# A change to a kernel

A Trainium2 kernel in raw Bass. Each change is traced through the code before it is run; then its result is given, and at the end why.

## The inputs

From the reference program:

~~~python
D_MODEL = 1024
BATCH = 1
SEQ = 512
DEPTH = 2
EPS = 1e-6
NEG_INF = -1e30
RET_HEADS = 4
RET_DK = 128
RET_DV = 128
RET_CHUNK = 128
RET_ROPE_BASE = 10000.0
SG_GROUPS = 4
SG_DIM = 128
SG_CHUNK = 128
DIL_PAIRS = ((128, 1), (512, 4), (2048, 16))
DIL_HEADS = 4
DIL_HD = 128
DIL_BLOCK = 128
N_DIL = 3
RET_KW = RET_HEADS * RET_DK
RET_W = RET_HEADS * RET_DV
SG_W = SG_GROUPS * SG_DIM
DIL_W = DIL_HEADS * DIL_HD
BRANCH_W = 512
N_BRANCH = 3
D_FF = ((8 * D_MODEL + 3 * 256 - 1) // (3 * 256)) * 256
IN_SPLITS = (RET_KW, RET_KW, RET_W, RET_W, SG_W, SG_W,
             N_DIL * DIL_W, N_DIL * DIL_W, N_DIL * DIL_W, N_BRANCH * D_MODEL)
N_IN = 10752
kernel_name = "hybrid_retention_gmlp_dilated_attention_trunk"
_drawn_inputs = setup_inputs
def setup_inputs(seed: int = 0) -> dict:
    key = jax.random.key(seed)
    ks = jax.random.split(key, 16)
    f32 = jnp.float32
    nrm = lambda k, shape: jax.random.normal(k, shape, f32)
    x = nrm(ks[0], (BATCH, SEQ, D_MODEL))
    g_mix = 1.0 + 0.02 * nrm(ks[1], (DEPTH, D_MODEL))
    w_in = nrm(ks[2], (DEPTH, D_MODEL, N_IN)) * D_MODEL ** -0.5
    ret_norm_g = 1.0 + 0.02 * nrm(ks[3], (DEPTH, RET_W))
    sg_ln_g = 1.0 + 0.02 * nrm(ks[4], (DEPTH, SG_W))
    sg_ln_b = 0.02 * nrm(ks[5], (DEPTH, SG_W))
    sg_w = nrm(ks[6], (DEPTH, SG_GROUPS, SG_CHUNK, SG_CHUNK)) * SG_CHUNK ** -0.5
    sg_b = 1.0 + 0.02 * nrm(ks[7], (DEPTH, SG_GROUPS, SG_CHUNK))
    dil_q_norm_g = 1.0 + 0.02 * nrm(ks[8], (DEPTH, DIL_HD))
    dil_k_norm_g = 1.0 + 0.02 * nrm(ks[9], (DEPTH, DIL_HD))
    w_branch = nrm(ks[10], (DEPTH, N_BRANCH, BRANCH_W, D_MODEL)) * BRANCH_W ** -0.5
    w_o = nrm(ks[11], (DEPTH, D_MODEL, D_MODEL)) * D_MODEL ** -0.5
    g_ffn = 1.0 + 0.02 * nrm(ks[12], (DEPTH, D_MODEL))
    w_gate_up = nrm(ks[13], (DEPTH, D_MODEL, 2 * D_FF)) * D_MODEL ** -0.5
    w_down = nrm(ks[14], (DEPTH, D_FF, D_MODEL)) * D_FF ** -0.5
    return {"x": x, "g_mix": g_mix, "w_in": w_in, "ret_norm_g": ret_norm_g,
            "sg_ln_g": sg_ln_g, "sg_ln_b": sg_ln_b, "sg_w": sg_w, "sg_b": sg_b,
            "dil_q_norm_g": dil_q_norm_g, "dil_k_norm_g": dil_k_norm_g,
            "w_branch": w_branch, "w_o": w_o, "g_ffn": g_ffn,
            "w_gate_up": w_gate_up, "w_down": w_down}
def setup_inputs(seed=0):
    import zlib
    import numpy as np
    out = dict(_drawn_inputs(seed))
    spreads = {}
    factors = {'ret_norm_g': 6.644,
     'sg_ln_g': 8.0,
     'sg_ln_b': 7.469,
     'sg_b': 5.884,
     'dil_q_norm_g': 8.0,
     'dil_k_norm_g': 8.0,
     'g_ffn': 2.948}
    for name, (base, spread) in spreads.items():
        noise = np.random.default_rng([zlib.crc32(name.encode()), seed]).standard_normal(out[name].shape)
        drawn = base * np.exp(spread * noise) if base else spread * noise
        out[name] = jnp.asarray(drawn.astype(out[name].dtype))
    for name, factor in factors.items():
        out[name] = (out[name] * factor).astype(out[name].dtype)
    return out
~~~

## The kernel

This version passes the check below. Parts that the changes do not touch are left out, as marked.

~~~python
from contextlib import ExitStack
import numpy as np
import concourse.bass as bass
from concourse import mybir
P = 128
D_MODEL = 1024
SEQ = 512
DEPTH = 2
EPS = 1e-6
HEADS = 4
N_GROUP = 3
# ... lines 12 to 18 stand in the diff
SCALE = float(P) ** -0.5
RAW_SLOTS = 3
PART_SLOTS = 3
# ... lines 22 to 27 left out
def tiles_of_layer():
# ... lines 29 to 38 left out
        return out
    t += gated(2)
    t += [("sv", c) for c in range(HEADS)] + [("su", c) for c in range(HEADS)]
# ... lines 42 to 63 stand in the diff
SLOT_BEFORE = [next((u for u in range(s - 1, -1, -1) if PART_SLOT[u] == PART_SLOT[s]), SLABS - PART_SLOTS + s)
               for s in range(SLABS)]
SPLIT_AHEAD = 2
SECOND_SLAB_AT = 4
PROJECTION_EVENTS = []
# ... lines 69 to 72 left out
PHASES = 4
assert DILATIONS[0] == (P, 1) and SEQ == PHASES * P
assert all(d % PHASES == 0 and w >= SEQ for w, d in DILATIONS[1:])
SCORE_BLOCKS = [(0, b, kb) for b in range(BLK) for kb in range(max(b - 1, 0), b + 1)]
# ... lines 77 to 83 left out
        g, b, _ = SCORE_BLOCKS[n]
# ... lines 85 to 92 left out
def schedule():
    pre = {i: [] for i in range(len(TILES))}
    post = {i: [] for i in range(len(TILES))}
# ... lines 96 to 134 left out
    for n in range(KT):
        post[AT["proj", 1, n]] += [("high", "m", n), ("low", "m", n)]
        for tile, which in ((AT["wo", n], 1), (AT["down", 1, n], "next")):
            post[tile] += [("high", "h", which, n), ("low", "h", which, n), ("square", "n", which, n)]
            if n > 0:
# ... lines 140 to 148 stand in the diff
    steps, split = [], SPLIT_AHEAD
    for i in range(len(TILES)):
# ... lines 151 to 175 left out
STEPS = schedule()
def keys(kind, *starts):
    return [s[1:] for s in STEPS if s[0] == kind and (not starts or s[1] in starts)]
class Signal:
    def __init__(self, sem, events, ahead=()):
        self.sem = sem
# ... lines 182 to 186 left out
    def at(self, base, *key):
        if "next" in key:
            key = key[1:] if key[0] == "next" else tuple(0 if k == "next" else k for k in key)
            return base + STRIDE + self.number[key]
        return base + self.number[key]
# ... lines 192 to 195 left out
S_USERS = []
for _s in STEPS:
    if _s[0] in ("scores", "rscore", "mix"):
        S_USERS.append(_s)
SQ_KEYS = keys("square")
SCALED_TILES = [t for t in TILES if t[0] in SCALED_ROLES]
# ... lines 202 to 209 stand in the diff
        def signal(name, events, ahead=()):
            return Signal(ctx.enter_context(nc.semaphore(name)), events, ahead)
        raw = sb("raw", [P, RAW_SLOTS, 8, P])
        w_high = sb("w_high", [P, PART_SLOTS, 8, P], F32R)
        w_low = sb("w_low", [P, PART_SLOTS, 8, P], F32R)
# ... lines 215 to 224 stand in the diff
        scaled = sb("scaled", [P, 2, SEQ])
        norm_rstd = sb("norm_rstd", [P, SEQ])
        decay_sb = sb("decay_sb", [P, SEQ])
# ... lines 228 to 230 left out
        ident = sb("identity", [P, P])
        ones = sb("ones", [P, P])
# ... lines 233 to 239 stand in the diff
        gqk = sb("gqk", [P, 1])
        first_gain = sb("first_gain", [P, KT])
# ... lines 242 to 247 left out
        pairs = sb("pairs", [P, 2, 2, BLK, 2])
# ... lines 249 to 267 left out
        gates = [work[:, 17 + n, :] for n in range(2)]
# ... lines 269 to 273 left out
        RS_OFF = [m * SEQ - P * m * (m - 1) // 2 for m in range(BLK)]
        psum = [ctx.enter_context(nc.psum_tensor(f"bank{i}", [P, SEQ], F32)) for i in range(8)]
        main_bank, score_bank, turn_bank = psum[0:2], psum[2:4], psum[4:6]
# ... lines 277 to 281 left out
        part_low_w = signal("weight_low_ready", keys("split_low"), split_ahead)
        tile_done = signal("slab_used_tile_done", PROJECTION_EVENTS)
        slab_used = Signal(tile_done.sem, PROJECTION_EVENTS)
        for i, bs in enumerate(BLOCKS):
# ... lines 286 to 292 stand in the diff
        stat_done = signal("stat_done", keys("stat"))
        rstd_kept = signal("norm_rstd_kept", keys("keep_rstd"))
        std_ready = signal("std_ready", keys("rstd"))
# ... lines 296 to 301 left out
        product = signal("product_ready", PROD_KEYS)
        h_ahead = [("h", 0, n) for n in range(KT)]
        high_ready = signal("high_ready", keys("high"), h_ahead)
        low_ready = signal("low_ready", keys("low"), h_ahead)
# ... lines 306 to 310 left out
        score_taken = signal("score_taken", [u for u in S_USERS])
# ... lines 312 to 315 left out
        shift_exp_ready = signal("shift_exp_ready", keys("weigh"))
        probs_ready = signal("probs_ready", keys("weigh"))
        probs_turned = signal("probs_turned", keys("ptrans"))
        probsT_stored = signal("probsT_stored", keys("ptrans"))
        pv_done = signal("pv_done", keys("pv"))
        ret_done = signal("ret_done", keys("rpv"))
        ret_copied = signal("ret_copied", keys("ocopy"))
        ln_var = signal("ln_var_ready", [()])
# ... lines 324 to 329 stand in the diff
        tables_loaded = ctx.enter_context(nc.semaphore("tables_loaded"))
        consts_set = ctx.enter_context(nc.semaphore("consts_set"))
        vec_loaded = ctx.enter_context(nc.semaphore("vec_loaded"))
        spatial_loaded = ctx.enter_context(nc.semaphore("spatial_loaded"))
        pairs_written = ctx.enter_context(nc.semaphore("pairs_written"))
        pairs_swapped = ctx.enter_context(nc.semaphore("pairs_swapped"))
# ... lines 336 to 344 left out
        def in_turn(stored):
            return stored.rearrange("p (a t) -> p t a", a=2)
# ... lines 347 to 379 left out
        def fill_up(eng, sig):
            eng.sem_inc(sig.sem, STRIDE - sig.ahead - sig.count)
        def close(eng, base, sigs):
            for sig in sigs:
                eng.wait_ge(sig.sem, base + sig.ahead + sig.count)
                fill_up(eng, sig)
        def parts(key):
# ... lines 387 to 412 stand in the diff
                    vec_loaded, 16)
            def load_spatial(layer):
                sp.dma_start(sgw[:, :, :], spatial[bass.ds(layer, 1)].rearrange("a p g n -> (a p) g n")).then_inc(
                    spatial_loaded, 16)
                sp.dma_start(row[:, :, :].rearrange("p r n -> p (r n)"),
                             rows[bass.ds(layer, 1)].rearrange("a r n -> (a r n)").partition_broadcast(P)).then_inc(
# ... lines 419 to 423 left out
            def behind(tile):
                return max(b[0] for b in BLOCKS[AT[tile]]) + RAW_SLOTS
# ... lines 426 to 436 left out
            def read_pairs(base, h):
                sp.wait_ge(pairs_written, 32 * (base // STRIDE * HEADS + h + 1))
                sp.dma_start(other[:, 1, :, :], pairs_dram[h, 0].rearrange("(p r) q -> p r q", r=PHASES)).then_inc(
                    pairs_swapped, 16)
                sp.dma_start(other[:, 0, :, :], pairs_dram[h, 1].rearrange("(b p) q -> p b q", p=P)).then_inc(
                    pairs_swapped, 16)
# ... lines 443 to 456 stand in the diff
            for layer in range(DEPTH):
                base = layer * STRIDE
                sp.wait_ge(low_ready.sem, low_ready.at(base, "h", 0, KT - 1))
                load_vecs(layer)
                for s in range(RAW_SLOTS, SLABS + RAW_SLOTS):
                    slot = (s if s < SLABS else s - SLABS) % RAW_SLOTS
# ... lines 463 to 465 left out
                        read_pairs(base, swap_at[s - 1])
                    before = s - RAW_SLOTS if s < SLABS else max(u for u in range(SLABS) if u % RAW_SLOTS == slot)
# ... lines 468 to 478 stand in the diff
                sp.wait_ge(vec_loaded, base + 16)
                sp.sem_inc(vec_loaded, STRIDE - 16)
                sp.wait_ge(decay_loaded, base + 16 * HEADS)
                sp.sem_inc(decay_loaded, STRIDE - 16 * HEADS)
            for n in range(KT):
                sp.wait_ge(tile_stored.sem, tile_stored.at((DEPTH - 1) * STRIDE, AT["down", 1, n]))
                sp.dma_start(out[:, n, :], xT[:, n, :]).then_inc(out_stored, 16)
            for s in range(RAW_SLOTS):
                sp.wait_ge(raw_loaded[s].sem, DEPTH * STRIDE + 16)
            sp.wait_ge(spatial_loaded, DEPTH * STRIDE + 32)
            sp.wait_ge(out_stored, 16 * KT)
        @block.tensor
        def _(pe):
            pe.wait_ge(consts_set, 4)
# ... lines 493 to 502 stand in the diff
                        pe.wait_ge(part_low_w.sem, part_low_w.at(base, s))
                    key, (hi, lo) = input_tile(i, k)
                    if key not in seen_inputs:
                        seen_inputs.add(key)
                        pe.wait_ge(low_ready.sem, low_ready.at(base, *key))
                    wh, wl = w_high[:, PART_SLOT[s], place, :], w_low[:, PART_SLOT[s], place, :]
                    matmul(o[:, :], wh, in_turn(hi), n == 0, False)
                    matmul(o[:, :], wh, in_turn(lo), False, False)
                    last = matmul(o[:, :], wl, in_turn(hi), False, n == len(blocks) - 1)
# ... lines 512 to 630 left out
        def _(act):
# ... lines 632 to 655 left out
            for base in range(0, DEPTH * STRIDE, STRIDE):
                for kind, *key in STEPS:
                    key = tuple(key)
                    if kind == "split_high":
# ... lines 660 to 666 stand in the diff
                        act.activation(sqrt_out[:, :], eps[:, :], ACT.Sqrt).then_inc(sqrt_loaded.sem, 1)
# ... lines 668 to 673 stand in the diff
                        src = scaled[:, SCALED_TILES.index(t) % 2, :]
                        if t[0] == "sv":
                            dst, func = src, ACT.Gelu_apprx_tanh
                        elif t[0] == "rg":
                            if t[1] > 1:
                                act.wait_ge(product.sem, product.at(base, "yr", t[1] - 2))
                            dst, func = ret_g[t[1] % 2], ACT.Silu
                        elif t[0] == "su":
                            dst, func = sg_u[t[1]], ACT.Gelu_apprx_tanh
                        else:
                            n = GATE_TILES.index(i)
                            dst, func = gates[n % 2], ACT.Sigmoid if t[0] == "gate" else ACT.Silu
# ... lines 686 to 726 left out
                    elif kind == "high":
                        if key[0] == "h":
                            tile = AT["wo", key[2]] if key[1] == 1 else AT["down", 1, key[2]]
                            act.wait_ge(tile_stored.sem, tile_stored.at(base, tile))
# ... lines 731 to 733 left out
                            act.wait_ge(pv_done.sem, pv_done.at(base, key[1], N_GROUP - 1))
                            src = out_bank[:, :]
# ... lines 736 to 742 stand in the diff
                        if key[0] == "v":
                            dst = v_tok[key[2]]
                        elif key[0] == "rv":
                            dst = ret_v[:, :, :]
                        else:
                            dst = sg_v[:, :, key[1] * P:(key[1] + 1) * P]
                        act.activation(dst, src, ACT.Copy).then_inc(v_stored.sem, 1)
                    elif kind == "expo":
                        h, step = key
# ... lines 752 to 779 left out
        def _(dve):
# ... lines 781 to 802 left out
            for base in range(0, DEPTH * STRIDE, STRIDE):
                chained = [0]
                def chain(ins):
                    ins.then_inc(vector_chain, 1)
                    chained[0] += 1
                    dve.wait_ge(vector_chain, base + chained[0])
                def product_slot(key):
                    n = PROD_KEYS.index(key)
                    if n >= 2:
                        dve.wait_ge(low_ready.sem, low_ready.at(base, *PROD_KEYS[n - 2]))
                    return prod[:, n % 2, :]
                tmp_read = []
                def tmp_free():
                    if tmp_read:
                        sig, key = tmp_read[-1]
                        dve.wait_ge(sig.sem, sig.at(base, *key))
                for kind, *key in STEPS:
# ... lines 820 to 822 left out
                    elif kind == "fill_split":
                        close(dve, base, [part_low_w])
# ... lines 825 to 831 stand in the diff
                    elif kind == "sumsq":
                        sum_squares(dve, base, *key[1:])
                    elif kind == "keep_rstd":
                        w, = key
                        dve.wait_ge(bcast_done.sem, bcast_done.at(base, "n", w))
                        dve.tensor_copy(norm_rstd[:, :], turn_bank[T_USERS.index(("bcast", "n", w)) % 2][:, :]).then_inc(
                            rstd_kept.sem, 1)
                        dve.wait_ge(rstd_kept.sem, rstd_kept.at(base, w))
                        if w == 0:
                            dve.wait_ge(vec_loaded, base + 16)
                            chain(dve.tensor_tensor(gqk[:, :], vec[:, 20:21], vec[:, 21:22], ALU.mult))
# ... lines 843 to 850 stand in the diff
                                u = SCALED_TILES[n - 2]
                                if u[0] in ("rq", "rk"):
# ... lines 853 to 881 left out
                        else:
                            g = AT["fgate", t[1], t[2]]
                            dve.wait_ge(activated.sem, activated.at(base, g))
                            dst = product_slot(("f", t[1], t[2]))
                            tmp_free()
                            tmp_read.append((tile_stored, (i,)))
                            chain(dve.tensor_tensor(tmp[:, :], src, norm_rstd[:, :], ALU.mult))
# ... lines 889 to 894 stand in the diff
                        dve.wait_ge(tile_stored.sem, tile_stored.at(base, AT[key]))
                        tmp_free()
                        dve.tensor_tensor(dst, src, rot[:, 0, :], ALU.mult)
# ... lines 898 to 901 left out
                    elif kind == "low":
                        dve.wait_ge(high_ready.sem, high_ready.at(base, *key))
                        hi, lo = parts(key)
                        if key[0] == "h":
# ... lines 906 to 911 stand in the diff
                        if key[0] == "cq":
                            if key[1] > 0:
# ... lines 914 to 920 left out
                    elif kind == "split_sq":
                        dve.wait_ge(sq_high_ready.sem, sq_high_ready.at(base, *key))
                        high, low = square_parts(key)
# ... lines 924 to 1023 left out
                    elif kind == "mix":
                        g, = key
                        dve.wait_ge(scored.sem, scored.at(base, "mix", g))
# ... lines 1027 to 1031 left out
                        ins = dve.tensor_tensor(tmp[:, :].rearrange("p (b n) -> p b n", b=BLK), src,
                                                row[:, 2:3, g * P:(g + 1) * P].broadcast_to([P, BLK, P]), ALU.add)
                        ins.then_inc(score_taken.sem, 1)
                        dve.wait_ge(score_taken.sem, score_taken.at(base, "mix", g))
# ... lines 1036 to 1038 left out
def _columns():
    ka, va, ga, ub, vb = 512, 1024, 1536, 2048, 2560
    qc = 3072
    kc, vc, gates = qc + 1536, qc + 3072, qc + 4608
    def of(t):
        if t[0] in "qkv":
            return {"q": qc, "k": kc, "v": vc}[t[0]] + t[2] * 512 + t[1] * P
        if t[0] == "gate":
            return gates + t[1] * D_MODEL + t[2] * P
        return {"rq": 0, "rk": ka, "rv": va, "rg": ga, "su": ub, "sv": vb}[t[0]] + t[1] * P
# ... lines 1049 to 1071 stand in the diff
    half = P // 2
    inv = (f(1.0) / (f(ROPE_BASE) ** (np.arange(half, dtype=f) / f(half)))).astype(f)
    ang = (np.arange(SEQ, dtype=f)[:, None] * inv[None, :]).astype(f)
    cos, sin = np.cos(ang).T.astype(f), np.sin(ang).T.astype(f)
    rotation = np.stack([np.concatenate([cos, cos]), np.concatenate([sin, -sin])], axis=1)
    log_g = np.log1p(-(2.0 ** (-5.0 - np.arange(HEADS))))
    dist = np.arange(SEQ)[None, :] - np.arange(P)[:, None]
    decay = np.where(dist[None] >= 0, np.exp(log_g[:, None, None] * np.maximum(dist, 0)) * SCALE, 0.0).astype(f)
    q, k = np.arange(P)[:, None], np.arange(P)[None, :]
    causal = k <= q
    blocks = [(q + P - k) <= DILATIONS[0][0], causal] + [causal & ((q - k) % (d // PHASES) == 0) for _, d in DILATIONS[2:]]
    masks = [np.where(b, 0.0, NEG) for b in blocks] + [np.where(q <= k, 1.0, 0.0)]
    masks = (np.stack(masks, axis=1).astype(f).view(np.uint32) >> 16).astype(np.uint16)
    return rotation.astype(f), decay, masks, np.eye(P, dtype=f)
def kernel(x, g_mix, w_in, ret_norm_g, sg_ln_g, sg_ln_b, sg_w, sg_b, dil_q_norm_g, dil_k_norm_g, w_branch, w_o,
# ... lines 1087 to 1093 left out
    rotation, decay, masks, ident = _constants()
# ... lines 1095 to 1106 left out
    nc = bacc.Bacc("TRN2", target_bir_lowering=False, num_devices=1)
    aps = [nc.dram_tensor(name, a.shape, mybir.dt.from_np(a.dtype), kind="ExternalInput").ap()
# ... lines 1109 to 1115 stand in the diff
~~~

## The check

Each version is built for the chip and then run in the instruction-level simulator with its race detector on. The run must end, and the outputs must be finite and agree with the reference within bounds. A version can fail by a data race, a semaphore race, a deadlock, NaN or inf, wrong values, a read of memory that it has not written, or a refusal by the build. The simulator fills memory that was never written with NaN and refuses most reads of bytes that still belong to an earlier tile.

## Change 1, to the kernel above

~~~diff
--- before.py
+++ after.py
@@ -12,7 +12,10 @@
 D_FF = 2816
 KT = D_MODEL // P
 BLK = SEQ // P
-FF_HALF = D_FF // P // 2
+FF_BLOCKS = (12, 10)
+PLAIN_PAIRS = 2
+PAIRS = D_FF // P // 2
+QUICK_UNITS = range(PLAIN_PAIRS, PAIRS)
 DILATIONS = ((128, 1), (512, 4), (2048, 16))
 ROPE_BASE = 10000.0
 NEG = -1e30
@@ -42,22 +45,43 @@
     t += gated(0) + gated(1)
     t += [("wo", n) for n in range(KT)]
     for half in range(2):
-        for j in range(FF_HALF):
-            t += [("fgate", half, j), ("fup", half, j)]
+        if half == 0:
+            for j in range(2 * PLAIN_PAIRS):
+                t += [("fgate", 0, j), ("fup", 0, j)]
+        for u in QUICK_UNITS:
+            if (2 * u >= FF_BLOCKS[0]) == (half == 1):
+                t += [("quick", u, step) for step in range(7)]
         t += [("down", half, n) for n in range(KT)]
     return t
+QUICK = (("a11", "b11"), ("s2", "t2"), ("a12", "b21"), ("s1", "t1"), ("s3", "t3"), ("s4", "b22"), ("a22", "t4"))
+A11B11, S2T2, A12B21, S1T1, S3T3, S4B22, A22T4 = range(7)
+ONTO = {A12B21: A11B11, S4B22: S1T1}
+BY_SCALAR = (A11B11, A12B21, S1T1)
+SUMS = ("t1", "t2", "t3", "t4")
 TILES = tiles_of_layer()
 AT = {t: i for i, t in enumerate(TILES)}
 def blocks_of_tiles():
     out, n = [], 0
     for t in TILES:
-        k = 4 if t[0] == "proj" else FF_HALF if t[0] == "down" else KT
+        k = 4 if t[0] == "proj" else FF_BLOCKS[t[1]] if t[0] == "down" else KT
         out.append([((n + i) // 8, (n + i) % 8, i) for i in range(k)])
         n += k
     assert n % 8 == 0
     return out, n // 8
 BLOCKS, SLABS = blocks_of_tiles()
 STRIDE = 16 * SLABS
+def sources():
+    row, out = 0, {}
+    for i, bs in enumerate(BLOCKS):
+        t = TILES[i]
+        for s in sorted({b[0] for b in bs}):
+            if s not in out:
+                if t[0] == "quick" and QUICK[t[2]][1] in SUMS:
+                    out[s] = (t[1], QUICK[t[2]][1])
+                else:
+                    out[s], row = row, row + 1
+    return out, row, {u: row + n for n, u in enumerate(QUICK_UNITS)}, row + len(QUICK_UNITS)
+SOURCE, _, B12_ROW, HOST_ROWS = sources()
 FIRST_USE = {s: min(i for i, b in enumerate(BLOCKS) if any(x[0] == s for x in b)) for s in range(SLABS)}
 LAST_BLOCK = {b[0]: (i, b) for i, bs in enumerate(BLOCKS) for b in bs}
 PART_SLOT = [s % PART_SLOTS for s in range(SLABS - PART_SLOTS)] + list(range(PART_SLOTS))
@@ -140,9 +164,20 @@
                 post[tile] += [("sumsq", "n", which, n)]
             if n == KT - 1:
                 pre[tile] += [("load_sqrt",)]
-    for half in range(2):
-        for j in range(FF_HALF):
-            post[AT["fup", half, j]] += [("high", "f", half, j), ("low", "f", half, j)]
+    for j in range(2 * PLAIN_PAIRS):
+        post[AT["fup", 0, j]] += [("high", "f", 0, j), ("low", "f", 0, j)]
+    for u in QUICK_UNITS:
+        post[AT["quick", u, S4B22]] += [("high", "f1", u), ("low", "f1", u)]
+        post[AT["quick", u, A22T4]] += [("second", u), ("high", "f2", u), ("low", "f2", u)]
+    post[AT["fup", 0, 0]] += [("normed", n) for n in range(4)]
+    post[AT["fgate", 0, 1]] += [("normed", n) for n in range(4, KT)]
+    post[AT["fup", 0, 1]] += [("part_high", "a11"), ("part_low", "a11"), ("input_sum", "s1")]
+    post[AT["fgate", 0, 2]] += [("input_sum", "s2"), ("part_high", "s2"), ("part_low", "s2")]
+    post[AT["fup", 0, 2]] += [("part_high", "s1"), ("part_low", "s1"), ("input_sum", "s3")]
+    post[AT["fgate", 0, 3]] += [("part_high", "s3"), ("part_low", "s3"), ("input_sum", "s4"), ("part_high", "s4"),
+                                ("part_low", "s4")]
+    post[AT["fup", 0, 3]] = [("part_high", "a12"), ("part_low", "a12")] + post[AT["fup", 0, 3]]
+    post[AT["quick", PLAIN_PAIRS, A11B11]] += [("part_high", "a22"), ("part_low", "a22")]
     post[AT["down", 1, KT - 2]] += [("fill_split",), ("split_high", "next", 0), ("split_low", "next", 0)]
     pre[AT["down", 1, KT - 1]] += [("split_high", "next", 1), ("split_low", "next", 1)]
     pre[AT["down", 1, 0]] = [("fill_ahead",)] + pre[AT["down", 1, 0]]
@@ -202,8 +237,10 @@
 STAT_GROUPS = keys("rstd")
 ROW_KEYS = keys("rowstat")
 PROD_KEYS = [s[1:] for s in STEPS if s[0] == "high" and s[1] not in ("yc", "h")]
+BY_VECTOR = [s[1:] for s in STEPS if s[0] == "evac" and not (TILES[s[1]][0] == "quick" and TILES[s[1]][2] in BY_SCALAR)]
+BY_SCALAR_KEYS = [s[1:] for s in STEPS if s[0] == "evac" and s[1:] not in BY_VECTOR]
 GATE_TILES = [i for i, t in enumerate(TILES) if t[0] in ("gate", "fgate")]
-def build(nc, x_in, weights, gain_first, vecs, spatial, rows, rotation, decay, masks, ident_in, pairs_dram, out):
+def build(nc, x_in, weights, sums_dram, gain_first, vecs, spatial, rows, rotation, decay, masks, ident_in, pairs_dram, out):
     with ExitStack() as ctx:
         def sb(name, shape, dt=F32):
             return ctx.enter_context(nc.sbuf_tensor(name, shape, dt))
@@ -215,10 +252,25 @@
         xT = sb("xT", [P, KT, SEQ])
         h_high = sb("h_high", [P, KT, SEQ], F32R)
         h_low = sb("h_low", [P, KT, SEQ], F32R)
+        def over(name, offset, shape, dt):
+            return nc.alloc_sbuf_tensor_at(name, shape, dt, offset=offset)
+        row_bytes = 4 * SEQ
+        in_high_at = nc.sbuf_base
         in_high = sb("in_high", [P, 12, SEQ], F32R)
+        in_low_at = nc.sbuf_base
         in_low = sb("in_low", [P, 12, SEQ], F32R)
+        normed = over("normed", in_high_at + 4 * row_bytes, [P, KT, 4, P], F32)
+        input_sum = over("input_sum", in_low_at + 4 * row_bytes, [P, 2, 4, 2 * P], F32)
+        work_at = nc.sbuf_base
         work = sb("work", [P, 19, SEQ])
-        ret_v = sb("ret_v", [P, BLK, P])
+        s_high = over("s_high", work_at, [P, 4, 4, 2 * P], F32R)
+        s_low = over("s_low", work_at + 8 * row_bytes, [P, 4, 4, 2 * P], F32R)
+        turned_at = nc.sbuf_base
+        turned = sb("turned", [P, 4, SEQ])
+        ret_v = turned[:, 3, :].rearrange("p (b e) -> p b e", b=BLK)
+        row = turned[:, 0:3, :]
+        a11_high = over("a11_high", turned_at, [P, 4, 2 * P], F32R)
+        a11_low = over("a11_low", turned_at + 2 * row_bytes, [P, 4, 2 * P], F32R)
         tmp = sb("tmp", [P, SEQ])
         prod = sb("prod", [P, 2, SEQ])
         sq = sb("sq", [P, 2, SEQ])
@@ -233,7 +285,6 @@
         ones_r = sb("ones_r", [P, P], F32R)
         vec = sb("vec", [P, 22])
         sgw = sb("sgw", [P, HEADS, P])
-        row = sb("row", [P, 3, SEQ])
         eps = sb("eps", [P, 1])
         eps_q = sb("eps_q", [P, 1])
         sqrt_out = sb("sqrt_out", [P, 1])
@@ -286,7 +337,13 @@
             for s in {b[0] for b in bs}:
                 if LAST_BLOCK[s] == (i, bs[-1]):
                     slab_used.number["slab", s] = tile_done.number[i,]
-        tile_stored = signal("tile_stored", keys("evac"))
+        tile_stored = signal("tile_stored", BY_VECTOR)
+        bank_copied = signal("bank_copied", BY_SCALAR_KEYS)
+        second_gate = signal("second_gate_ready", keys("second"))
+        normed_ready = signal("normed_ready", keys("normed"))
+        input_summed = signal("input_summed", keys("input_sum"))
+        part_high = signal("part_high_ready", keys("part_high"))
+        part_low = signal("part_low_ready", keys("part_low"))
         activated = signal("activated", [k for k in keys("evac") if TILES[k[0]][0] in ACTIVATED_ROLES])
         squared = signal("squared", keys("square"), [("n", 0, n) for n in range(KT)])
         summed = signal("squares_summed", keys("sumsq"), [("n", 0, n) for n in range(1, KT)])
@@ -324,6 +381,7 @@
         ln_std = signal("ln_std_ready", [()])
         sqrt_loaded = signal("sqrt_loaded", [(i,) for i in range(len(keys("load_sqrt")))])
         ln_done = signal("ln_done", keys("ln"))
+        weights_summed = ctx.enter_context(nc.semaphore("weights_summed"))
         vector_chain = ctx.enter_context(nc.semaphore("vector_chain"))
         ident_loaded = ctx.enter_context(nc.semaphore("ident_loaded"))
         first_gain_loaded = ctx.enter_context(nc.semaphore("first_gain_loaded"))
@@ -387,26 +445,95 @@
             kind = key[0]
             if kind == "h":
                 return h_high[:, key[2], :], h_low[:, key[2], :]
+            if kind in ("f1", "f2"):
+                slot, at = 2 * key[1] % FF_BLOCKS[0], 2 * P * (kind == "f2")
+                return in_high[:, slot:slot + 2, at:at + 2 * P], in_low[:, slot:slot + 2, at:at + 2 * P]
             n = {"yc": 0, "ys": 0, "yr": 4, "m": 4, "f": 0}[kind] + key[-1]
             return in_high[:, n, :], in_low[:, n, :]
         def input_tile(i, k):
             t = TILES[i]
             key = {"proj": lambda: ({2: "yc", 0: "yr", 1: "ys"}[t[1]], k),
-                   "wo": lambda: ("m", k), "down": lambda: ("f", t[1], k)}.get(
+                   "wo": lambda: ("m", k),
+                   "down": lambda: ("f", 0, k) if FF_BLOCKS[0] * t[1] + k < 2 * PLAIN_PAIRS else
+                   ("f2", (FF_BLOCKS[0] * t[1] + k) // 2)}.get(
                 t[0], lambda: ("h", 1 if t[0] in ("fgate", "fup") else 0, k))()
+            if t[0] == "down":
+                return key, (in_high[:, k, :], in_low[:, k, :])
             return key, parts(key)
+        def quarter(name):
+            i, k = int(name[1]) - 1, int(name[2]) - 1
+            return normed[:, 4 * k:4 * k + 4, :, :].rearrange("p k (r i) q -> p k i r q", i=2)[:, :, i, :, :]
+        def as_quarter(stored):
+            return stored.rearrange("p k (r q) -> p k r q", r=2)
+        def input_source(name):
+            if name[0] == "a":
+                return quarter(name)
+            return {"s1": as_quarter(input_sum[:, 0, :, :]), "s2": as_quarter(input_sum[:, 1, :, :]),
+                    "s3": quarter("a21"), "s4": quarter("a11")}[name]
+        def input_parts(name):
+            if name == "a11":
+                return a11_high[:, :, :], a11_low[:, :, :]
+            if name[0] == "a":
+                n = 0 if name == "a12" else 2
+                return tuple(h[:, n:n + 2, :].rearrange("p a (b n) -> p (a b) n", b=2) for h in (h_high, h_low))
+            n = int(name[1]) - 1
+            return s_high[:, n, :, :], s_low[:, n, :, :]
+        kept_first, kept_s1t1, sum2, sum3 = sq[:, 0, :], sq[:, 1, :], scaled[:, 0, :], scaled[:, 1, :]
+        first_gate = gates[0]
+        def bank_of(base, i):
+            return main_bank[(base // STRIDE * len(TILES) + i) % 2]
+        def wait_evacuated(eng, base, i):
+            if (i,) in BY_SCALAR_KEYS:
+                eng.wait_ge(bank_copied.sem, bank_copied.at(base, i))
+            else:
+                eng.wait_ge(tile_stored.sem, tile_stored.at(base, i))
         def sum_squares(eng, base, w, n):
             eng.wait_ge(squared.sem, squared.at(base, "n", w, n))
             if n > 1:
                 eng.wait_ge(summed.sem, summed.at(base, "n", w, n - 1))
             eng.tensor_tensor(ssq, sq[:, 0, :] if n == 1 else ssq, sq[:, n % 2, :], ALU.add).then_inc(summed.sem, 1)
         block = ctx.enter_context(nc.Block())
+        @block.gpsimd
+        def _(pool):
+            started = [0]
+            def sum_weights(dst, src, add):
+                if add:
+                    pool.dma_start(dst, src, accum_op=ALU.add, max_dma_last_dim=8 * P * 4).then_inc(weights_summed, 16)
+                else:
+                    pool.dma_start(dst, src).then_inc(weights_summed, 16)
+                started[0] += 1
+            for layer in range(DEPTH):
+                for n, u in enumerate(QUICK_UNITS):
+                    first = AT["quick", u, 0]
+                    b11, b21, b22 = (weights[layer * HOST_ROWS + SOURCE[BLOCKS[first + step][0][0]]]
+                                     for step in (A11B11, A12B21, S4B22))
+                    b12 = weights[layer * HOST_ROWS + B12_ROW[u]]
+                    t1, t2, t3, t4 = (sums_dram[layer, n, w] for w in range(4))
+                    sum_weights(t1, b11, False)
+                    sum_weights(t3, b22, False)
+                    pool.wait_ge(weights_summed, 16 * started[0])
+                    sum_weights(t1, b12, True)
+                    sum_weights(t3, b12, True)
+                    pool.wait_ge(weights_summed, 16 * started[0])
+                    sum_weights(t2, t1, False)
+                    pool.wait_ge(weights_summed, 16 * started[0])
+                    sum_weights(t2, b22, True)
+                    pool.wait_ge(weights_summed, 16 * started[0])
+                    sum_weights(t4, t2, False)
+                    pool.wait_ge(weights_summed, 16 * started[0])
+                    sum_weights(t4, b21, True)
+                    pool.wait_ge(weights_summed, 16 * started[0])
         @block.sync
         def _(sp):
-            def load(base, s, row_of):
-                slot = s % RAW_SLOTS
-                sp.dma_start(raw[:, slot, :, :].rearrange("p a n -> p (a n)"),
-                             weights[bass.ds(row_of, 1)].rearrange("a p n -> (a p) n")).then_inc(
+            def load(layer, s):
+                slot, source = s % RAW_SLOTS, SOURCE[s]
+                if isinstance(source, tuple):
+                    n = source[0] - PLAIN_PAIRS
+                    sp.wait_ge(weights_summed, 16 * 8 * (layer * len(QUICK_UNITS) + n + 1))
+                    source = sums_dram[layer, n, SUMS.index(source[1])]
+                else:
+                    source = weights[layer * HOST_ROWS + source]
+                sp.dma_start(raw[:, slot, :, :].rearrange("p a n -> p (a n)"), source).then_inc(
                     raw_loaded[slot].sem, 16)
             def load_vecs(layer):
                 sp.dma_start(vec[:, :], vecs[bass.ds(layer, 1)].rearrange("a p n -> (a p) n")).then_inc(
@@ -443,14 +570,14 @@
             decay_at = {behind(("k", 1, 0)): 0} | {load_behind("rscore", h - 1, BLK - 1): h
                                                     for h in range(1, HEADS)}
             sp.dma_start(first_gain[:, :], gain_first).then_inc(first_gain_loaded, 16)
-            load(0, 0, 0)
+            load(0, 0)
             for n in range(KT):
                 sp.dma_start(xT[:, n, :], x_in[:, n, :]).then_inc(x_loaded[n], 16)
                 if n == SECOND_SLAB_AT:
-                    load(0, 1, 1)
+                    load(0, 1)
             sp.dma_start(ident[:, :], ident_in).then_inc(ident_loaded, 16)
             for s in range(SPLIT_AHEAD, RAW_SLOTS):
-                load(0, s, s)
+                load(0, s)
             sp.dma_start(mask_bits[:, :, :], masks).then_inc(tables_loaded, 16)
             sp.dma_start(rot[:, :, :], rotation).then_inc(tables_loaded, 16)
             load_spatial(0)
@@ -468,11 +595,11 @@
                     sp.wait_ge(part_low_w.sem, part_low_w.at(base, before))
                     if s >= SLABS:
                         fill_up(sp, raw_loaded[slot])
-                    load(base, slot if s >= SLABS else s, layer * SLABS + s)
+                    load(layer + s // SLABS, s % SLABS)
                     if s in decay_at:
                         load_decay(base, decay_at[s])
-                    if s == behind(("proj", 1, 0)):
-                        sp.wait_ge(score_taken.sem, score_taken.at(base, "mix", HEADS - 1))
+                    if s == behind(("down", 1, 0)):
+                        sp.wait_ge(tile_done.sem, tile_done.at(base, AT["quick", PAIRS - 1, A22T4]))
                         sp.wait_ge(spatial_loaded, base + 32)
                         sp.sem_inc(spatial_loaded, STRIDE - 32)
                         load_spatial(layer + 1)
@@ -493,10 +620,30 @@
             def matmul(o, w, m, start, stop):
                 return pe.matmul(o, w, m, start=start, stop=stop)
             seen_inputs = set()
+            def quick(base, i, o):
+                _, u, step = TILES[i]
+                slot = PART_SLOT[BLOCKS[i][0][0]]
+                high, low = input_parts(QUICK[step][0])
+                if u == PLAIN_PAIRS:
+                    pe.wait_ge(part_low.sem, part_low.at(base, QUICK[step][0]))
+                pe.wait_ge(part_low_w.sem, part_low_w.at(base, BLOCKS[i][0][0]))
+                for k in range(4):
+                    hi, lo = in_turn(high[:, k, :]), in_turn(low[:, k, :])
+                    for c in range(2):
+                        part = o[:, c * 2 * P:(c + 1) * 2 * P]
+                        wh, wl = w_high[:, slot, 2 * k + c, :], w_low[:, slot, 2 * k + c, :]
+                        onto = step in ONTO
+                        pe.matmul(part, wh, hi, start=k + c == 0 and not onto, stop=False, skip_group_check=onto)
+                        pe.matmul(part, wh, lo, start=False, stop=False, skip_group_check=onto)
+                        last = pe.matmul(part, wl, hi, start=False, stop=k == 3 and c == 1, skip_group_check=onto)
+                last.then_inc(tile_done.sem, 1)
             def main(base, i, first, end):
                 if i >= 2 and first == 0:
-                    pe.wait_ge(tile_stored.sem, tile_stored.at(base, i - 2))
-                o, blocks = main_bank[i % 2], BLOCKS[i]
+                    wait_evacuated(pe, base, i - 2)
+                o, blocks = bank_of(base, i), BLOCKS[i]
+                if TILES[i][0] == "quick":
+                    quick(base, i, o)
+                    return
                 for n in range(first, end):
                     s, place, k = blocks[n]
                     if FIRST_USE[s] == i and (n == 0 or blocks[n - 1][0] != s):
@@ -660,7 +807,7 @@
                         split(base, *key)
                     elif kind == "fill_ahead":
                         close(act, base, [squared, sq_high_ready, rowstd_ready, high_ready, activated, std_ready, v_stored, exp_ready,
-                                          shift_exp_ready, probsT_stored, ret_copied, ln_std])
+                                          shift_exp_ready, probsT_stored, ret_copied, ln_std, bank_copied, second_gate, part_high])
                     elif kind == "fill_split":
                         close(act, base, [part_high_w])
                     elif kind == "load_sqrt":
@@ -668,6 +815,27 @@
                     elif kind == "evac":
                         i, = key
                         t = TILES[i]
+                        if t[0] == "quick":
+                            if t[2] in BY_SCALAR:
+                                act.wait_ge(tile_done.sem, tile_done.at(base, i))
+                            if t[2] == A11B11:
+                                if t[1] > PLAIN_PAIRS:
+                                    act.wait_ge(tile_stored.sem, tile_stored.at(base, AT["quick", t[1] - 1, S2T2]))
+                                act.activation(kept_first, bank_of(base, i)[:, :], ACT.Copy).then_inc(bank_copied.sem, 1)
+                            elif t[2] == A12B21:
+                                if t[1] > PLAIN_PAIRS:
+                                    act.wait_ge(product.sem, product.at(base, "f1", t[1] - 1))
+                                else:
+                                    act.wait_ge(product.sem, product.at(base, "f", 0, 2 * PLAIN_PAIRS - 1))
+                                act.activation(first_gate, bank_of(base, i)[:, :], ACT.Silu).then_inc(bank_copied.sem, 1)
+                            elif t[2] == S1T1:
+                                if t[1] > PLAIN_PAIRS:
+                                    act.wait_ge(product.sem, product.at(base, "f2", t[1] - 1))
+                                act.activation(kept_s1t1, bank_of(base, i)[:, :], ACT.Copy).then_inc(bank_copied.sem, 1)
+                            elif t[2] == A22T4:
+                                act.wait_ge(tile_stored.sem, tile_stored.at(base, i))
+                                act.activation(sum3, sum3, ACT.Silu).then_inc(second_gate.sem, 1)
+                            continue
                         if t[0] not in ACTIVATED_ROLES:
                             continue
                         act.wait_ge(tile_stored.sem, tile_stored.at(base, i))
@@ -736,7 +904,21 @@
                         else:
                             act.wait_ge(product.sem, product.at(base, *key))
                             src = prod[:, PROD_KEYS.index(key) % 2, :]
+                        if key[0] in ("f1", "f2"):
+                            act.activation(parts(key)[0], src.rearrange("p (a n) -> p a n", a=2), ACT.Copy).then_inc(
+                                high_ready.sem, 1)
+                            continue
                         act.activation(halves(parts(key)[0]), parted(src), ACT.Copy).then_inc(high_ready.sem, 1)
+                    elif kind == "part_high":
+                        name, = key
+                        if name in ("a12", "a22"):
+                            act.wait_ge(tile_done.sem, tile_done.at(base, AT["fup", 0, 2 * PLAIN_PAIRS - 1]))
+                        if name[0] == "a":
+                            act.wait_ge(normed_ready.sem, normed_ready.at(base, 4 * int(name[2]) - 1))
+                        else:
+                            act.wait_ge(input_summed.sem, input_summed.at(base, name))
+                        act.activation(as_quarter(input_parts(name)[0]), input_source(name), ACT.Copy).then_inc(
+                            part_high.sem, 1)
                     elif kind == "vtrans":
                         act.wait_ge(v_turned.sem, v_turned.at(base, *key))
                         src = turn_bank[T_USERS.index((kind,) + key) % 2][:, :].rearrange("p (b e) -> p b e", b=BLK)
@@ -825,7 +1007,7 @@
                     elif kind == "fill_ahead":
                         close(dve, base, [summed, sq_split, low_ready, rstd_kept, rstd_ready, product, rotated, k_scaled,
                                           score_taken, max_ready, pairs_ready, shift_ready, probs_ready, ln_var,
-                                          ln_done])
+                                          ln_done, normed_ready, input_summed, part_low])
                         dve.wait_ge(vector_chain, base + chained[0])
                         dve.sem_inc(vector_chain, STRIDE - chained[0])
                         chained_before = chained[0]
@@ -843,8 +1025,32 @@
                     elif kind == "evac":
                         i, = key
                         t = TILES[i]
+                        if (i,) in BY_SCALAR_KEYS:
+                            continue
                         dve.wait_ge(tile_done.sem, tile_done.at(base, i))
-                        src = main_bank[i % 2][:, :]
+                        src = bank_of(base, i)[:, :]
+                        if t[0] == "quick":
+                            first = i - t[2]
+                            if t[2] == S2T2:
+                                dve.wait_ge(bank_copied.sem, bank_copied.at(base, first + A11B11))
+                                dve.tensor_tensor(sum2, src, kept_first, ALU.add).then_inc(tile_stored.sem, 1)
+                            elif t[2] == S3T3:
+                                dve.wait_ge(tile_stored.sem, tile_stored.at(base, first + S2T2))
+                                dve.tensor_tensor(sum3, src, sum2, ALU.add).then_inc(tile_stored.sem, 1)
+                                dve.wait_ge(bank_copied.sem, bank_copied.at(base, first + S1T1))
+                                dve.wait_ge(tile_stored.sem, tile_stored.at(base, i))
+                                chain(dve.tensor_tensor(kept_s1t1, kept_s1t1, sum3, ALU.subtract))
+                            elif t[2] == S4B22:
+                                tmp_free()
+                                dve.tensor_tensor(tmp[:, :], src, sum2, ALU.subtract).then_inc(tile_stored.sem, 1)
+                                dve.wait_ge(tile_stored.sem, tile_stored.at(base, i))
+                                dve.wait_ge(bank_copied.sem, bank_copied.at(base, first + A12B21))
+                                dst = product_slot(("f1", t[1]))
+                                tmp_read.append((product, ("f1", t[1])))
+                                dve.tensor_tensor(dst, first_gate, tmp[:, :], ALU.mult).then_inc(product.sem, 1)
+                            else:
+                                dve.tensor_tensor(sum3, src, sum3, ALU.add).then_inc(tile_stored.sem, 1)
+                            continue
                         if t[0] in SCALED_ROLES:
                             n = SCALED_TILES.index(t)
                             if n >= 2:
@@ -889,6 +1095,36 @@
                             chain(dve.tensor_tensor(dst, tmp[:, :], gates[GATE_TILES.index(g) % 2], ALU.mult))
                             dve.sem_inc(product.sem, 1)
                             dve.sem_inc(tile_stored.sem, 1)
+                    elif kind == "second":
+                        u, = key
+                        dve.wait_ge(second_gate.sem, second_gate.at(base, u))
+                        dst = product_slot(("f2", u))
+                        dve.tensor_tensor(dst, sum3, kept_s1t1, ALU.mult).then_inc(product.sem, 1)
+                    elif kind == "normed":
+                        n, = key
+                        dve.scalar_tensor_tensor(normed[:, n, :, :], xT[:, n, :].rearrange("p (q m) -> p m q", m=4),
+                                                 vec[:, n:n + 1], norm_rstd[:, :].rearrange("p (q m) -> p m q", m=4),
+                                                 ALU.mult, ALU.mult).then_inc(normed_ready.sem, 1)
+                    elif kind == "input_sum":
+                        name, = key
+                        if name == "s1":
+                            dve.wait_ge(normed_ready.sem, normed_ready.at(base, KT - 1))
+                            a, b, op = quarter("a21"), quarter("a22"), ALU.subtract
+                        elif name == "s2":
+                            dve.wait_ge(input_summed.sem, input_summed.at(base, "s1"))
+                            a, b, op = input_source("s1"), quarter("a11"), ALU.subtract
+                        elif name == "s3":
+                            a, b, op = quarter("a11"), quarter("a21"), ALU.subtract
+                        else:
+                            dve.wait_ge(input_summed.sem, input_summed.at(base, "s3"))
+                            a, b, op = input_source("s2"), quarter("a12"), ALU.add
+                        dve.tensor_tensor(input_source(name), a, b, op).then_inc(input_summed.sem, 1)
+                    elif kind == "part_low":
+                        name, = key
+                        dve.wait_ge(part_high.sem, part_high.at(base, name))
+                        high, low = input_parts(name)
+                        dve.tensor_tensor(as_quarter(low), input_source(name), as_quarter(high),
+                                          ALU.subtract).then_inc(part_low.sem, 1)
                     elif kind == "rotate":
                         dst, half = ret_q if key[0] == "rq" else ret_k, P // 2
                         src = scaled[:, SCALED_TILES.index(key) % 2, :]
@@ -906,6 +1142,10 @@
                             low_of_x(lo, hi, key[2], vec[:, 0:KT] if key[1] == 1 else vec[:, KT:2 * KT])
                             continue
                         src = out_bank[:, :] if key[0] == "yc" else prod[:, PROD_KEYS.index(key) % 2, :]
+                        if key[0] in ("f1", "f2"):
+                            dve.tensor_tensor(lo, src.rearrange("p (a n) -> p a n", a=2), hi, ALU.subtract).then_inc(
+                                low_ready.sem, 1)
+                            continue
                         dve.tensor_tensor(halves(lo), parted(src), halves(hi), ALU.subtract).then_inc(low_ready.sem, 1)
                     elif kind == "rstd":
                         dve.wait_ge(std_ready.sem, std_ready.at(base, *key))
@@ -1049,23 +1289,33 @@
     return of
 def _weights(w_in, w_branch, w_o, w_gate_up, w_down):
     of = _columns()
-    out = np.empty((DEPTH * SLABS + RAW_SLOTS, P, 8, P), np.float32)
+    out = np.empty((DEPTH * HOST_ROWS + RAW_SLOTS, P, 8, P), np.float32)
     for layer in range(DEPTH):
         for t, blocks in zip(TILES, BLOCKS):
+            if t[0] == "quick":
+                def quarter(inner, up):
+                    w = w_gate_up[layer][4 * P * (inner - 1):4 * P * inner,
+                                         (up - 1) * D_FF + 2 * t[1] * P:(up - 1) * D_FF + 2 * (t[1] + 1) * P]
+                    return w.reshape(4, P, 2, P).transpose(1, 0, 2, 3).reshape(P, 8, P)
+                name = QUICK[t[2]][1]
+                if name[0] == "b":
+                    out[layer * HOST_ROWS + SOURCE[blocks[0][0]]] = quarter(int(name[1]), int(name[2]))
+                out[layer * HOST_ROWS + B12_ROW[t[1]]] = quarter(1, 2)
+                continue
             if t[0] == "proj":
                 src, col, row0 = w_branch[layer, t[1]], t[2] * P, 0
             elif t[0] == "wo":
                 src, col, row0 = w_o[layer], t[1] * P, 0
             elif t[0] in ("fgate", "fup"):
-                src, col, row0 = w_gate_up[layer], (D_FF if t[0] == "fup" else 0) + (t[1] * FF_HALF + t[2]) * P, 0
+                src, col, row0 = w_gate_up[layer], (D_FF if t[0] == "fup" else 0) + t[2] * P, 0
             elif t[0] == "down":
-                src, col, row0 = w_down[layer], t[2] * P, t[1] * FF_HALF * P
+                src, col, row0 = w_down[layer], t[2] * P, t[1] * FF_BLOCKS[0] * P
             else:
                 src, col, row0 = w_in[layer], of(t), 0
             for s, place, k in blocks:
                 r = row0 + k * P
-                out[layer * SLABS + s, :, place, :] = src[r:r + P, col:col + P]
-    out[DEPTH * SLABS:] = out[:RAW_SLOTS]
+                out[layer * HOST_ROWS + SOURCE[s], :, place, :] = src[r:r + P, col:col + P]
+    out[DEPTH * HOST_ROWS:] = out[:RAW_SLOTS]
     return out.reshape(-1, P, 8 * P)
 def _constants():
     f = np.float32
@@ -1109,7 +1359,8 @@
            for name, a in arrays.items()]
     out = nc.dram_tensor("out_t", (P, KT, SEQ), F32, kind="ExternalOutput").ap()
     pairs = nc.dram_tensor("pairs_by_token", (HEADS, 2, SEQ, 2), F32, kind="Internal").ap()
-    build(nc, *aps, pairs, out)
+    sums = nc.dram_tensor("weight_sums", (DEPTH, len(QUICK_UNITS), 4, P, 8 * P), F32, kind="Internal").ap()
+    build(nc, *aps[:2], sums, *aps[2:], pairs, out)
     r = run_bass_kernel_spmd(nc, [arrays], core_ids=[0])
     y = r.results[0]["out_t"]
     return np.ascontiguousarray(y.transpose(2, 1, 0).reshape(1, SEQ, D_MODEL))
~~~

### Trace

1. Hunks in order.
 - Constants and tile list: `FF_BLOCKS = (12, 10)`, 4 plain gate/up pairs, 9 "quick" units of 7 tiles each. `SOURCE`, `B12_ROW` and `HOST_ROWS` are new.
 - Schedule: steps `normed`, `input_sum`, `part_high`, `part_low`, `second`, `f1`, `f2`.
 - Evacuation keys split into `BY_VECTOR` and `BY_SCALAR_KEYS`.
 - Overlays: `normed` and `input_sum` on `in_high`/`in_low`; `s_high`/`s_low` on `work`; `a11_*`, `row`, `ret_v` on `turned`.
 - New signals and `weights_summed`; a GpSimd DMA block; `load` reindexed; `load_spatial` moved.
 - PE `quick`, `bank_of`; ACT and DVE branches; host weights and the internal `sums` tensor.

2. Algebra. t1=b11+b12, t3=b22+b12, t2=t1+b22, t4=t2+b21; s1=a21-a22, s2=s1-a11, s3=a11-a21, s4=s2+a12. `sum2` = s2t2+a11b11. `sum3` = sum2+s3t3 = a21b11-a22b11-a22b12-a22b22. Adding a22t4 leaves a21b11+a22b21, the second gate. s1t1-sum3 = a21b12+a22b22, the second up. s1t1+s4b22-sum2 = a11b12+a12b22, the first up. a11b11+a12b21 is the first gate. All four are right.

3. Is the token order right? `normed` holds token 4q+m at (m,q). `quarter` takes m=2r+i and stores (r,q); `in_turn` streams (q,r), so column 2q+r is token 2(2q+r)+i. `parts` puts f1 at 0:256 and f2 at 256:512, and down's `in_turn` interleaves the two halves. This gives natural order. `normed` multiplies by `norm_rstd` and the gain `vec[:, n:n+1]`, the gain the `low` step uses for h of kind 1, so no later scaling is owed.

4. Block alignment. `quick` assumes places 0..7 of a single slab. Proj contributes 32 blocks per branch, down 0 contributes 96, down 1 contributes 80, and the others 8 each, so every quick tile starts at place 0. Host layout `reshape(4,P,2,P).transpose(1,0,2,3)` makes the place 2k+c, matching `2 * k + c`.

5. Overlay sizes. `normed`: 8·512·4 = 16 KiB, rows 4–11 of `in_high`. `input_sum`: 8 KiB, rows 4–7 of `in_low`. `s_high` and `s_low`: rows 0–7 and 8–15 of `work`; gates are rows 17 and 18. `a11_high` and `a11_low`: two rows each of `turned`. Everything fits; `turned` equals the old `row` plus `ret_v`.

6. Does f1 of unit 2 overwrite live `normed` bytes? It writes `in_high` rows 4–5. The last reader, `part_low` a22, is posted after A11B11. ACT's `high` f1 waits for the DVE product at S4B22, a later DVE instruction in strict FIFO. Plain f uses rows 0–3 only. The old "m" readers in rows 4–11 are wo matmuls, finished before the evacuations of gate/up tiles on DVE.

7. In-place sums. s3 goes into the a21 quarter after s1 read it. s4 goes into the a11 quarter; a11's readers are ACT `part_high` a11 (DVE waited for it in `part_low` a11), `part_low` a11 itself, s2 and s3, the last closed by `input_summed.at(base, "s3")`. s2 is read from `input_sum[:, 1]`, still intact.

8. a12 and a22 go into `h_high` rows 0–3, which plain gate/up tiles read. `act.wait_ge(tile_done.sem, ... AT["fup", 0, 2 * PLAIN_PAIRS - 1])` closes that. The next layer's h writes wait on down 1 evacuations, after every quick matmul.

9. Banks. A unit runs steps 0..6 alternating banks. Step 2 adds onto step 0 and step 5 onto step 3, each two tiles apart, so the same bank. Each waits `wait_evacuated(i - 2)`: `bank_copied` of step 0 or 3, so ACT has read the partial first. Step 4 waits for step 2's Silu, step 6 for step 4's `tile_stored`. The next unit's step 0 waits for step 5.
 Start flag: only k+c==0 with no onto. By the Trainium skill's PSUM page, `first_mm` clears the bits over the whole 2 KiB bank, so the c=1 half's first matmul overwrites. Later ones add, and the onto steps find their bits set. That page also allows a synchronised read in mid-group.

10. Tile count changes parity: 8+63 gate/up tiles against 44, odd against even, so `main_bank[i % 2]` would break at the layer boundary. `bank_of` uses the running number. Layer 1's tile 0 has no i-2 wait; it needs down 1 n=6 evacuated. Slab 0's `split_low` "next" sits in that tile's post list and PE waits `part_low_w`; tile 1 follows tile 0, which needs h 7, after down 1 n=7. The place of evac relative to post lists is in omitted lines.

11. Scratch reuse. `kept_first`: the next A11B11 waits `tile_stored` of the previous S2T2. `first_gate`: the next A12B21 waits product f1, and unit 2 waits product f(0,3). `kept_s1t1`: waits product f2. `sum3`: ACT's in-place Silu waits `tile_stored` A22T4, and DVE `second` waits `second_gate`. `sum2` for unit 2 overwrites `scaled[0]`, read by ACT for fgate; DVE waits `bank_copied` A11B11, a later ACT instruction. DVE read-after-write: S3T3 waits S2T2's `tile_stored`, S4B22 waits its own, and the subtraction is chained.

12. Deadlock question: A22T4 on ACT waits for DVE's sum, then `second` waits for ACT. The order DVE, ACT, DVE has no cycle. Product slots: f1 of unit 2 waits low f(0,2), f2 waits low f(0,3), both earlier. `PROD_KEYS` order f1,f2 equals the increment order.

13. GpSimd. Eight DMAs per unit, 128 counts; the SP threshold `16 * 8 * (layer*9+n+1)` gives 128 first and 2304 last. Every dependent accumulate follows a wait for the full started count, as the skill's DMA page requires for an accumulate beside another access of the same bytes. No later unit starts before that wait, so a threshold has one meaning. Accumulating from GpSimd is the legal engine.

14. `load_spatial` at `behind(("down", 1, 0))` = SLABS-9+3, inside the loop. It waits for the last quick tile, whose slab is already loaded, so there is no cycle, and a11's PE reads end first. a11's writes over `row` and `ret_v` follow ln, mix and rpv via `normed_ready` and earlier DVE waits. Layer 1's `ret_v` write follows a later PE event.

15. Prefetch past the end: layer 2, sources 0..2, index 2·HOST_ROWS+0..2, covered by `+ RAW_SLOTS` rows. The new per-layer signals are closed at `fill_ahead`, the place that already closed product and high.

16. No fault was found. The riskiest accesses are the f1/f2 writes over `normed`, closed by `act.wait_ge(product.sem, ...)`, and the accumulation onto an already copied bank, closed by `wait_evacuated(pe, base, i - 2)`. Residual doubt is the builder's view of the half-bank group and of omitted schedule lines. The forecast is a pass.

Verdict before the run: it passes the check (chance of passing: 77 in 100).

### Result

The version passed the check. It also gave the right result on a Trainium2 chip.

## Why change 1 passed

A near version failed with a data race:

~~~text
PsumBankConflict: PSUM bank conflict (core 0): PE WRITE(bank0) and the earlier DVE READ(bank0) both use PSUM bank 0, partitions 0-31, and nothing orders them: the earlier instruction is DVE instruction #825 and engine PE is only synchronized with DVE instructions through #823.
Prior Instruction I-17498 : DVE TensorTensor wait:S[slab_used_tile_done]>=219 out=[dt.float32@xT_set+3584:[[4096, 128], [1, 512]]] in=[dt.float32@bank0_set:[[512, 128], [1, 512]], dt.float32@xT_set+3584:[[4096, 128], [1, 512]]] op=AluOpType.add  update:S[tile_stored]++1
[cut]
~~~

From that version to this one (the hunks that bear on the fault; 2 others are left out):

~~~diff
--- before.py
+++ after.py
@@ -481,4 +481,6 @@
         kept_first, kept_s1t1, sum2, sum3 = sq[:, 0, :], sq[:, 1, :], scaled[:, 0, :], scaled[:, 1, :]
         first_gate = gates[0]
+        def bank_of(base, i):
+            return main_bank[(base // STRIDE * len(TILES) + i) % 2]
         def wait_evacuated(eng, base, i):
             if (i,) in BY_SCALAR_KEYS:
@@ -639,5 +641,5 @@
                 if i >= 2 and first == 0:
                     wait_evacuated(pe, base, i - 2)
-                o, blocks = main_bank[i % 2], BLOCKS[i]
+                o, blocks = bank_of(base, i), BLOCKS[i]
                 if TILES[i][0] == "quick":
                     quick(base, i, o)
@@ -1027,5 +1029,5 @@
                             continue
                         dve.wait_ge(tile_done.sem, tile_done.at(base, i))
-                        src = main_bank[i % 2][:, :]
+                        src = bank_of(base, i)[:, :]
                         if t[0] == "quick":
                             first = i - t[2]
~~~

The place most likely to break is the seam between layers. The first two tiles of a layer have no bank wait, because `if i >= 2 and first == 0:` skips them. The original kernel has 84 input tiles (10752/128), 24 proj, 8 wo, 44 gate/up and 16 down, or 176, if the part-printed tile list follows those widths. That is even, so `main_bank[i % 2]` kept alternating across the seam. Now 8 + 63 gate/up tiles make 203, so the last tile of layer 0 has index 202, in bank 0, and tile 0 of layer 1 would take bank 0 as well.

The near version kept `main_bank[i % 2]`. Its message shows this: DVE #825 adds bank 0 to `xT_set+3584`, row 7, the evacuation of `("down", 1, 7)`, while PE writes bank 0, synchronized only through #823. The PE writer is not named, but is likely tile 0 of layer 1.

`bank_of` counts tiles across layers, so tile 0 takes bank 1, last read for `("down", 1, 6)`. Tile 1 takes bank 0 after tile 0 has waited for `low_ready` of h 7, which follows the read of bank 0 for `("down", 1, 7)`. The rule, that different engines on one bank and quadrant need ordering, is in the Trainium skill's PSUM page and in the message.

The trace in hindsight. The forecast was right. Step 10 decided it: it found the change from even to odd, named `main_bank[i % 2]` as what would break at the layer boundary, and gave `bank_of` as the cure. Recounted: 9 units of 7 tiles make 63, 8 DMAs of 16 make 128 per unit, 18 units make 2304, and `behind(("down", 1, 0))` is SLABS-9+3. Step 10 left the order of evacuation and post lists to omitted lines; the pass settles for the simulator that tile 0 is ordered after the read of `("down", 1, 6)`. The pass also settles step 16's doubt about the builder and the half-bank group, and the chip run gave the right result too.

To carry over. When a change alters the number of tiles per layer and banks alternate by tile index, check the parity of the total at the layer boundary, where the first two tiles carry no bank wait of their own.
